# A change to a kernel

A Trainium2 kernel in Tile. Each change is traced through the code before it is run; then its result is given, and at the end why.

## The inputs

From the reference program:

~~~python
D_MODEL = 1024
BATCH = 1
SEQ = 256
DEPTH = 2
F32 = jnp.float32
GRID_W = 64
CTX_LEN = 256
EPS = 1e-6
LRU_WIDTH = D_MODEL // 2
LRU_BLOCKS = 8
LRU_BLOCK = LRU_WIDTH // LRU_BLOCKS
LRU_C = 8.0
CONV_W = 4
CONV_PAD = (2, 1)
GLA_HEADS = 4
GLA_DK = 64
GLA_DV = 128
GLA_KEY = GLA_HEADS * GLA_DK
GLA_VAL = GLA_HEADS * GLA_DV
GLA_RANK = 16
GLA_TAU = 16.0
GLA_CHUNK = 64
MIX_WIDTH = LRU_WIDTH + GLA_VAL
EVEN_SPLITS = (LRU_WIDTH, LRU_WIDTH, GLA_KEY, GLA_KEY, GLA_VAL, GLA_VAL, GLA_RANK, GLA_RANK)
EVEN_IN = sum(EVEN_SPLITS)
ATT_HEADS = 8
KV_HEADS = 2
Q_PER_KV = ATT_HEADS // KV_HEADS
HEAD_DIM = 128
ROPE_THETA = 10000.0
Q_BLOCK = 128
QKV_SPLITS = (ATT_HEADS * HEAD_DIM, KV_HEADS * HEAD_DIM, KV_HEADS * HEAD_DIM)
QKV_WIDTH = sum(QKV_SPLITS)
N_GROUPS = 4
EXPERTS_PER_GROUP = 4
N_EXPERTS = N_GROUPS * EXPERTS_PER_GROUP
EXPERT_HIDDEN = 512
TOP_K = 2
kernel_name = "hybrid_rglru_gla_gqa_hmoe_dit"
~~~

The reference program's inputs, by name, type and shape:

~~~text
x: float32 [1, 256, 1024]
c: float32 [1, 1024]
ctx: float32 [1, 256, 1024]
c_ctx: float32 [1024]
norm1: float32 [2, 1024]
norm2: float32 [2, 1024]
w_ada: float32 [2, 1024, 6144]
b_ada: float32 [2, 6144]
ev_w_in: float32 [1, 1024, 2592]
ev_conv_w: float32 [1, 4, 512]
ev_conv_b: float32 [1, 512]
ev_lru_wa: float32 [1, 2, 8, 64, 64]
ev_lru_ba: float32 [1, 2, 512]
ev_lru_wi: float32 [1, 2, 8, 64, 64]
ev_lru_bi: float32 [1, 2, 512]
ev_lru_lam: float32 [1, 2, 512]
ev_gla_wg: float32 [1, 2, 16, 256]
ev_gla_bg: float32 [1, 2, 256]
ev_gla_norm: float32 [1, 128]
ev_w_out: float32 [1, 1024, 1024]
od_w_qkv: float32 [1, 1024, 1536]
od_q_norm: float32 [1, 128]
od_k_norm: float32 [1, 128]
od_w_o: float32 [1, 1024, 1024]
moe_wg: float32 [2, 1024, 4]
moe_bg: float32 [2, 4]
moe_we: float32 [2, 1024, 16]
moe_be: float32 [2, 16]
moe_w1: float32 [2, 16, 1024, 512]
moe_w3: float32 [2, 16, 1024, 512]
moe_w2: float32 [2, 16, 512, 1024]
~~~

## The kernel

This version passes the check below. Parts that the changes do not touch are left out, as marked.

~~~python
from contextlib import ExitStack
import numpy as np
import concourse.bass as bass
import concourse.tile as tile
from concourse import mybir
from concourse._compat import with_exitstack
from concourse.masks import make_identity
F32 = mybir.dt.float32
F32R = mybir.dt.float32r
BF16 = mybir.dt.bfloat16
I32 = mybir.dt.int32
AF = mybir.ActivationFunctionType
ALU = mybir.AluOpType
AX = mybir.AxisListType
PSUM = bass.MemoryType.PSUM
DRAM = bass.MemoryType.DRAM
P = 128
D = 1024
KD = D // P
NTOK = 512
EPS = 1e-6
NE = 16
FAR = 16384.0
HEADS = 4
CH = 64
GELU_C = 0.7978845608028654
ADA_PER = 2
ADA_GAP = 8
N_TMP0 = 6
N_WIDE = 8
# ... lines 31 to 33 left out
X4 = 1
YB = 1
B1_ = 1
ATT_LAG = 2
N_ACC = 4
N_RAW = 4
N_SPLIT = 4
@with_exitstack
def backbone(ctx, tc, I, out, dbg=None):
    nc = tc.nc
    act, dve, pool, pe, sp = nc.scalar, nc.vector, nc.gpsimd, nc.tensor, nc.sync
    const = ctx.enter_context(tc.tile_pool(name="const", bufs=1))
    rt = ctx.enter_context(tc.tile_pool(name="rt", bufs=1))
    raw_p = ctx.enter_context(tc.tile_pool(name="raw", bufs=N_RAW))
    split_p = ctx.enter_context(tc.tile_pool(name="split", bufs=N_SPLIT))
    acc_p = ctx.enter_context(tc.tile_pool(name="acc", bufs=N_ACC, space=PSUM))
    aux_p = ctx.enter_context(tc.tile_pool(name="aux", bufs=3, space=PSUM))
    ada_p = ctx.enter_context(tc.tile_pool(name="ada", bufs=1, space=PSUM))
    dram = ctx.enter_context(tc.tile_pool(name="dram", bufs=1, space=DRAM))
    def D_(name, ap):
        if dbg is not None:
            dbg(name, ap)
    def acc():
        return acc_p.tile([P, 512], F32, tag="acc", name="acc")
    def aux():
        return aux_p.tile([P, 512], F32, tag="aux", name="aux")
    order, where = [], {}
    slots = [(raw_p, "raw")] * N_RAW
    def plan(key, src):
        where[key] = len(order)
        order.append((key, src))
    def plan_unit(name, w, b):
        for h in range(2):
            plan((name, b, h), w[b, :, h * 2048:(h + 1) * 2048])
    def ada_src(l, j, k):
        return I["w_ada"][l].rearrange("(p k) n -> p k n", k=KD)[:, k, j * 2048:(j + 1) * 2048]
    loaded = {}
    state = {"next": 0, "turn": 0, "high": True}
    class Pair:
        def __init__(self, *tiles):
            self.tiles = tiles
        def __getitem__(self, key):
            a, b = key[1].start, key[1].stop
            return self.tiles[a // 1024][:, a % 1024:(b - 1) % 1024 + 1]
    def pump(end):
        while state["next"] < min(len(order), end):
# ... lines 80 to 87 left out
            elif pl is split_p:
                r = Pair(*(pl.tile([P, 1024], F32R, tag=t, name="raw").bitcast(F32) for t in ("hi", "lo")))
                for n in range(2):
                    sp.dma_start(r.tiles[n], src[:, n * 1024:(n + 1) * 1024])
            else:
                r = pl.tile([P, 2048], F32, tag=tag, name="raw")
# ... lines 94 to 97 left out
    def feed(key):
        state["fed"] = where[key]
        pump(state["fed"] + len(slots))
        return loaded.pop(key)
    def more_slots(pl, n):
        slots[state["turn"]:state["turn"]] = [(pl, "raw")] * n
        pump(state["fed"] + 1 + len(slots))
# ... lines 105 to 116 left out
    def plan_ada(n):
        for a in ada_left[:n]:
            plan(("ada", *a), ada_src(*a))
        del ada_left[:n]
    plan_ada(ADA_GAP)
    def w13(n, l, e, h):
        w = I[("w1", "w3")[n]][l, e].rearrange("(p k) n -> p (k n)", k=KD)
        plan((n, l, e, h), w[:, h * 2048:(h + 1) * 2048])
    def w2_(l, e, h):
        w = I["w2"][l, e].rearrange("(p k) n -> p (k n)", k=4)
        plan((2, l, e, h), w[:, h * 2048:(h + 1) * 2048])
# ... lines 128 to 150 left out
    ident = const.tile([P, P], F32, name="ident")
    make_identity(nc, ident)
    cv = const.tile([P, KD, 2], F32, name="cv")
    sp.dma_start(cv, I["cvec"])
    n1c = const.tile([P, 2, KD], F32, name="n1c")
    sp.dma_start(n1c, I["n1c"])
    mod = [const.tile([P, 512], F32, name=f"mod{l}") for l in range(2)]
    for l in range(2):
        sp.dma_start(mod[l], I["bada"][l])
    cT = const.tile([P, KD, 42], F32, name="cT")
    pool.memset(cT, 0.0)
    ce = const.tile([P, KD, 2], F32, name="ce")
# ... lines 163 to 166 left out
    half_neg = const.tile([P, 16], F32, name="half_neg")
    pool.memset(half_neg, -0.5)
    def rsqrt(dst, ssum, n, scale):
        v = const.tile([P, n], F32, tag="rs_v", name="rs_v", bufs=3)
        dve.tensor_scalar(v, ssum, scale, EPS, op0=ALU.mult, op1=ALU.add)
        rsqrt_of(dst, v, n)
    def rsqrt_of(dst, v, n):
        t = const.tile([P, n], F32, tag="rs_t", name="rs_t", bufs=3)
        pool.tensor_tensor(dst, v, half_neg[:, 0:n], op=ALU.pow)
        dve.tensor_tensor(t, dst, dst, op=ALU.mult)
        dve.scalar_tensor_tensor(t, t, -0.5, v, op0=ALU.mult, op1=ALU.mult)
        dve.scalar_tensor_tensor(dst, t, 1.5, dst, op0=ALU.add, op1=ALU.mult)
    ada_ps = {}
    def ada_step(l, j, k):
        if k == 0:
            ada_ps["ps"] = ada_p.tile([P, 512], F32, tag="ada", name="ada")
        ps, b = ada_ps["ps"], 3 * l + j
        r = feed(("ada", l, j, k))
        for c in range(4):
            pe.matmul(ps[32 * c:32 * c + 32, :], cT[:, k, 10 - 2 * b:42 - 2 * b], r[:, c * 512:(c + 1) * 512],
                      start=(k == 0), stop=(k == KD - 1))
        if k == KD - 1:
            dve.tensor_tensor(mod[l], ps, mod[l], op=ALU.add)
    ada_todo = [(l, j, k) for l in range(2) for j in range(3) for k in range(KD)]
    def ada_go(n):
        for _ in range(min(n, len(ada_todo))):
            ada_step(*ada_todo.pop(0))
    def ada_cols(l):
# ... lines 195 to 199 left out
        A1 = const.tile([P, KD, 2], F32, name=f"A1{l}")
        B1 = const.tile([P, KD, 2], F32, name=f"B1{l}")
# ... lines 202 to 207 left out
    def rows(alloc, i, b, m, c, row_alloc=None):
        t = alloc("modc")
        pool.dma_start(t.rearrange("(c r) n -> c r n", r=32)[c:c + 2, 0, :],
                       m.rearrange("(c r) n -> c r n", r=32)[c:c + 2, 2 * b + i, :])
        out_ = []
        for h in range(2):
            r = (row_alloc or alloc)("row")
            pool.partition_broadcast(r, t[32 * (c + h):32 * (c + h) + 1, :])
            out_.append(r)
        return out_
    def rows_pe(alloc, i, b, m, c):
        out_ = []
        for h in range(2):
            ps, r = aux(), alloc("row")
            n = 32 * (c + h) + 2 * b + i
            pe.matmul(ps, ident[:, n:n + 1].to_broadcast([P, P]), m, start=True, stop=True)
            act.activation(r, ps, AF.Copy)
            out_.append(r)
        return out_
    def carve(wide):
        left = []
        def take(name):
            if not left:
                w = wide(name)
                left.extend(w[:, m, :] for m in range(4))
            return left.pop(0)
        return take
    def scale2(alloc, l):
        n2 = alloc("n2")
        sp.dma_start(n2, I["n2rows"][l])
        dve.scalar_tensor_tensor(n2, mod[l], 1.0, n2, op0=ALU.add, op1=ALU.mult)
        return n2
    def split(src, on_act=True):
        hi = split_p.tile([P, 1024], F32R, tag="hi", name="whi")
        lo = split_p.tile([P, 1024], F32R, tag="lo", name="wlo")
        with ExitStack() as high:
            if state["high"]:
                high.enter_context(tc.high_priority())
            if on_act:
                act.activation(hi, src, AF.Copy)
            else:
                dve.tensor_copy(hi, src)
            dve.tensor_tensor(lo, src, hi.bitcast(F32), op=ALU.subtract)
        return hi, lo
    def mm3(ps, a, b, first, last):
        pe.matmul(ps, a[0], b[0], start=first, stop=False)
        pe.matmul(ps, a[0], b[1], start=False, stop=False)
        pe.matmul(ps, a[1], b[0], start=False, stop=last)
    pending = []
    def flush():
        todo = list(pending)
        pending.clear()
        for f in todo:
            f()
    def unit_cols(name, b, hT, done, tokens_still, tiles=range(4), halves=(0, 1), after=None, on_act=True,
                  by_tile=False):
# ... lines 264 to 298 left out
    xres = const.tile([P, 4, D], F32, name="xres")
    def norm_T(hp, wide):
        ss = const.tile([P, 4], F32, name="ss1")
        rs = const.tile([P, 4], F32, name="rs1")
        hhi = hp.tile([P, KD, NTOK], F32R, tag="hhi", name="hhi")
        hlo = hp.tile([P, KD, NTOK], F32R, tag="hlo", name="hlo")
        for t in range(4):
            jk = split_p.tile([P, D], F32R, tag="hi", name="jk")
            act.activation(jk, xres[:, t, :], AF.Square, accum_out=ss[:, t:t + 1])
            rsqrt(rs[:, t:t + 1], ss[:, t:t + 1], 1, 1.0 / D)
        for t in range(4):
            dve.tensor_scalar(xres[:, t, :], xres[:, t, :], rs[:, t:t + 1], None, op0=ALU.mult)
        xts = []
        for k in range(KD):
            ps = aux()
            for t in range(4):
                pe.transpose(ps[:, t * P:(t + 1) * P], xres[:, t, k * P:(k + 1) * P], ident)
            if k % 4 == 0:
                xw = wide("xw")
# ... lines 318 to 329 left out
    rwt = rt.tile([P, 2, KD, 20], F32, name="rwt")
    rbt = rt.tile([P, 2, 20], F32, name="rbt")
    pri = rt.tile([P, 4], F32, name="pri")
    tri = rt.tile([P, 2, P], BF16, name="tri")
    iota = rt.tile([P, P], F32, name="iota")
    tid = rt.tile([P, 4], F32, name="tid")
    def load_router():
        sp.dma_start(rwt, I["rw"])
        sp.dma_start(rbt, I["rb"])
        sp.dma_start(pri, I["pri"])
        sp.dma_start(iota, I["iota"])
        sp.dma_start(tid, I["tid"])
        pool.memset(tri, 1.0)
        pool.affine_select(tri[:, 0, :], tri[:, 0, :], pattern=[[1, P]], compare_op=ALU.is_gt, fill=0.0,
                           base=0, channel_multiplier=-1)
    h2d = {l: dram.tile([(4, 2)[l] * P, D], F32, name=f"h2d{l}") for l in range(2)}
    yd = {l: dram.tile([2 * (4, 2)[l] * P, D], F32, name=f"yd{l}") for l in range(2)}
    def fetch_moe(l, d4, t, NT):
        ys = d4("ya"), d4("yb")
        for k, y in enumerate(ys):
            sp.dma_start(y, yd[l][(k * NT + t) * P:(k * NT + t + 1) * P, :])
        return ys
    def add_moe(l, ys, t, NT, g2):
        ya, yb = ys
        pool.tensor_tensor(ya, ya, yb, op=ALU.add)
        for n in range(2):
            sl = slice(n * 512, (n + 1) * 512)
            x = xres[:, 4 - NT + t, sl]
            dve.tensor_tensor(ya[:, sl], ya[:, sl], g2[n], op=ALU.mult)
            dve.tensor_tensor(x, x, ya[:, sl], op=ALU.add)
    class Route:
        pass
    ssq = rt.tile([P, 4, 2], F32, name="ssq")
    def square(t, n, jk):
        act.activation(jk, xres[:, t, n * 512:(n + 1) * 512], AF.Square, accum_out=ssq[:, t, n:n + 1])
        if n == 0:
            dve.tensor_scalar(ssq[:, t, 0:1], ssq[:, t, 0:1], 1.0 / D, EPS, op0=ALU.mult, op1=ALU.add)
        else:
            dve.scalar_tensor_tensor(ssq[:, t, 1:2], ssq[:, t, 1:2], 1.0 / D, ssq[:, t, 0:1],
                                     op0=ALU.mult, op1=ALU.add)
    def mod2(l, wide, tmp, streams):
        n2 = scale2(tmp, l)
        A2, B2 = {}, {}
        cut = carve(wide) if wide else tmp
        for i in streams:
            A2[i] = rows(tmp, i, 3 * l + 2, n2, 0, cut)
        for i in streams:
            B2[i] = rows(tmp, i, 3 * l + 1, mod[l], 2, cut)
        return A2, B2
    def route(l, NT, tmp, stream, h2_of, AB):
        R = Route()
        t0 = 4 - NT
        A2, B2 = AB
        pl = ada_p.tile([P, 512], F32, tag="ada", name="pl") if l else acc()
        R.h2 = {}
        def tile_(t):
            i = stream(t)
            x = xres[:, t0 + t, :]
            rs = rt.tile([P, 1], F32, tag=f"r2{t}", name="r2")
            rsqrt_of(rs, ssq[:, t0 + t, 1:2], 1)
            h2 = R.h2[t] = h2_of(t)
            hv = h2.rearrange("q (k p) -> q p k", k=KD)
            for n in range(2):
                a = tmp("xa2")
# ... lines 394 to 396 left out
            if l == 0:
                sp.dma_start(h2d[l][t * P:(t + 1) * P, :], h2)
        def logits(t):
            h2 = R.h2[t]
            for hf in range(2):
                ps = aux()
                for kk in range(4):
                    k = 4 * hf + kk
                    pe.transpose(ps[:, kk * P:(kk + 1) * P], h2[:, k * P:(k + 1) * P], ident)
                hT = tmp("h2T")
                act.activation(hT, ps, AF.Copy)
                for kk in range(4):
                    pe.matmul(pl[:, t * 20:(t + 1) * 20], hT[:, kk * P:(kk + 1) * P], rwt[:, l, 4 * hf + kk, :],
                              start=(hf + kk == 0), stop=(4 * hf + kk == 7))
        R.tile, R.logits = tile_, logits
        R.finish = lambda: route_end(R, l, NT, pl)
        return R
    def route_end(R, l, NT, pl):
        NTK = NT * P
        def st(name, *shape):
            return rt.tile([P, NT, *shape], F32, tag=name, name=name)
# ... lines 418 to 421 left out
        def bc(a, n=4):
            return a.to_broadcast([P, NT, n])
        def first_max(x, nm):
            m, eq, km, oh = st(nm + "m", 1), st(nm + "e", 4), st(nm + "k", 1), st(nm + "o", 4)
            dve.tensor_reduce(m, x, axis=AX.X, op=ALU.max)
            dve.tensor_tensor(eq, x, bc(m), op=ALU.is_equal)
            dve.tensor_tensor(eq, eq, pri3, op=ALU.mult)
            dve.tensor_reduce(km, eq, axis=AX.X, op=ALU.max)
            dve.tensor_tensor(oh, pri3, bc(km), op=ALU.is_equal)
            return m, oh
        gm, go = first_max(lg[:, :, 0:4], "g")
        ex, gs, es, tm = st("ex", 4), st("gs", 1), st("es", 4), st("tm", 4, 4)
# ... lines 434 to 443 left out
        M = [st(f"M{k}", 4, 4) for k in range(2)]
# ... lines 445 to 448 left out
        M = [m.rearrange("p t g e -> p t (g e)") for m in M]
        Mb = rt.tile([P, NT, NE], BF16, tag="Mb", name="Mb")
# ... lines 451 to 467 left out
        cnt = rt.tile([P, 1], F32, tag="cnt", name="cnt")
        R.cnt = rt.tile([P, 1], I32, tag="cnti", name="cnti")
        dve.tensor_reduce(cnt, pp[:, 64:64 + NE], axis=AX.X, op=ALU.max)
        dve.tensor_copy(R.cnt, cnt)
        def prepare():
            tp_ = st("tp_", NE)
            R.pk = [st(f"pk{k}", 1) for k in range(2)]
            R.vals = []
            for k in range(2):
                dve.tensor_tensor(tp_, M[k], pos, op=ALU.mult)
                dve.tensor_reduce(R.pk[k], tp_, axis=AX.X, op=ALU.add)
                v = rt.tile([P, NT, 3, NE], F32, tag=f"vals{k}", name=f"vals{k}")
                row = rt.tile([P, NT], F32, tag=f"dst{k}", name=f"dst{k}")
                dve.tensor_scalar(row, tid[:, 0:NT], float(k * NTK), None, op0=ALU.add)
                for n, s in enumerate((tid[:, 0:NT], row, wq[k].rearrange("p t o -> p (t o)"))):
                    dve.tensor_tensor(v[:, :, n, :], M[k], s.unsqueeze(2).to_broadcast([P, NT, NE]), op=ALU.mult)
                R.vals.append(v)
        def tables(base, nm):
            ps = aux()
            for n in range(2 * NT):
                t, k = n // 2, n % 2
                oh = rt.tile([P, P], F32, tag="oh", name="oh", bufs=2)
                dve.tensor_scalar(oh, iota, float(base), R.pk[k][:, t, :], op0=ALU.add, op1=ALU.is_equal)
                pe.matmul(ps[:, 0:48], oh, R.vals[k][:, t].rearrange("p a e -> p (a e)"),
                          start=(n == 0), stop=(n == 2 * NT - 1))
            w = rt.tile([P, NE], F32, tag=nm + "w", name=nm + "w")
            ix = rt.tile([P, 2 * NE], I32, tag=nm + "i", name=nm + "i")
            far = rt.tile([P, 2 * NE], F32, tag=nm + "f", name=nm + "f")
            dve.tensor_scalar(far, ps[:, 0:32], 0.0, FAR, op0=ALU.is_equal, op1=ALU.mult)
            dve.scalar_tensor_tensor(far, ps[:, 0:32], -1.0, far, op0=ALU.add, op1=ALU.add)
            dve.tensor_copy(ix, far)
            dve.tensor_copy(w, ps[:, 32:48])
            return ix, w
        R.M, R.pos, R.wq, R.prepare, R.tables = M, pos, wq, prepare, tables
        return R
    def gather(l, dst, idx):
        n = h2d[l].shape[0]
        pool.indirect_dma_start(out=dst, out_offset=None, in_=h2d[l],
                                in_offset=bass.IndirectOffsetOnAxis(ap=idx, axis=0),
                                bounds_check=n - 1, oob_is_err=False)
    def scatter(l, idx, src):
        n = yd[l].shape[0]
        pool.indirect_dma_start(out=yd[l], out_offset=bass.IndirectOffsetOnAxis(ap=idx, axis=0),
                                in_=src, in_offset=None, bounds_check=n - 1, oob_is_err=False)
    def spare(l, wk, d4, e, jx, jw, nb=2):
        ci = wk.tile([P, 2], I32, tag="ci", name="ci")
        cw = wk.tile([P, 1], F32, tag="cw", name="cw")
        dve.tensor_copy(ci[:, 0:1], jx[:, bass.ds(e, 1)])
        dve.tensor_copy(ci[:, 1:2], jx[:, bass.ds(e + NE, 1)])
        dve.tensor_copy(cw, jw[:, bass.ds(e, 1)])
        xg = d4("xgv")
        pool.memset(xg, 0.0)
        gather(l, xg, ci[:, 0:1])
        xT = d4("xTv")
        for hf in range(2):
            ps = aux()
            for kk in range(4):
                k = 4 * hf + kk
                pe.transpose(ps[:, kk * P:(kk + 1) * P], xg[:, k * P:(k + 1) * P], ident)
            act.activation(xT[:, hf * 512:(hf + 1) * 512], ps, AF.Copy)
        he = wk.tile([P, 4, P], F32, tag="he", name="hev", bufs=nb)
        for m in range(4):
            ps = aux()
            for n, w in enumerate((I["w1"], I["w3"])):
                wt = d4("wv")
                src = w[l, bass.ds(e, 1)].rearrange("o (p k) n -> (o p) k n", k=KD)
                sp.dma_start(wt.rearrange("p (k n) -> p k n", k=KD), src[:, :, m * P:(m + 1) * P])
                for k in range(KD):
                    pe.matmul(ps[:, n * P:(n + 1) * P], xT[:, k * P:(k + 1) * P], wt[:, k * P:(k + 1) * P],
                              start=(k == 0), stop=(k == KD - 1))
            sl = wk.tile([P, 512], F32, tag="sl", name="slv", bufs=nb)
            act.activation(sl[:, 0:P], ps[:, 0:P], AF.Silu)
            dve.tensor_tensor(he[:, m, :], sl[:, 0:P], ps[:, P:2 * P], op=ALU.mult)
        ps = aux()
        for k in range(4):
            pe.transpose(ps[:, k * P:(k + 1) * P], he[:, k, :], ident)
        hT = wk.tile([P, 512], F32, tag="sl", name="hTv", bufs=nb)
        act.activation(hT, ps, AF.Copy)
        y = d4("yv")
        for m in range(4):
            wt = d4("wv")
            src = I["w2"][l, bass.ds(e, 1)].rearrange("o (k p) n -> (o p) k n", p=P)
            sp.dma_start(wt.rearrange("p (k n) -> p k n", k=4), src[:, :, m * 256:(m + 1) * 256])
            ps = aux()
            for k in range(4):
                pe.matmul(ps[:, 0:256], hT[:, k * P:(k + 1) * P], wt[:, k * 256:(k + 1) * 256],
                          start=(k == 0), stop=(k == 3))
            act.activation(y[:, m * 256:(m + 1) * 256], ps[:, 0:256], AF.Copy, scale=cw)
        scatter(l, ci[:, 1:2], y)
    for t in range(4):
        src = I["ctx"] if t < 2 else I["x"]
        sp.dma_start(xres[:, t, :], src[(t % 2) * P:(t % 2 + 1) * P, :])
    pa = ExitStack()
    hp = pa.enter_context(tc.tile_pool(name="hp", bufs=1))
    tp = pa.enter_context(tc.tile_pool(name="tp", bufs=N_TMP0))
    wp = pa.enter_context(tc.tile_pool(name="wp", bufs=N_WIDE))
    def tmp(name="t"):
        return tp.tile([P, 512], F32, tag="t", name=name)
    def wide(name="w"):
        return wp.tile([P, 4, 512], F32, tag="w", name=name)
    hT = norm_T(hp, wide)
    pcol = const.tile([P, 4, 12], F32, name="pcol")
# ... lines 570 to 572 left out
    hb = const.tile([P, 4, 4], F32, name="hb")
    dve.tensor_scalar(hb, pcol[:, :, 5:9], 0.5, None, op0=ALU.mult)
    lam = pcol[:, :, 9:11]
    sp4, nsp4, e_, w_, w2s, s_ = (const.tile([P, 4, 2], F32, name=f"lam{n}") for n in range(6))
# ... lines 577 to 592 left out
    def take_xa(m, ps):
        act.activation(xa[:, m, :], ps, AF.Copy)
        v, o = (x[:, m, :].rearrange("p (s n) -> p s n", s=2) for x in (xa, u))
        dve.tensor_scalar(o, v, pcol[:, m, 2:3], pcol[:, m, 4:5], op0=ALU.mult, op1=ALU.add)
        for j in (0, 1, 3):
            a, b = max(0, 2 - j), 256 - max(0, j - 2)
            dve.scalar_tensor_tensor(o[:, :, a:b], v[:, :, a + j - 2:b + j - 2], pcol[:, m, j:j + 1], o[:, :, a:b],
                                     op0=ALU.mult, op1=ALU.add)
    hsum = {}
    def lru(d):
        th, a, b, q = (wide(n) for n in ("th", "a", "b", "q"))
        for m in range(4):
# ... lines 605 to 612 left out
            dve.scalar_tensor_tensor(b[:, m, :], b[:, m, :], 1.0, u[:, m, :], op0=ALU.add, op1=ALU.mult)
            pool.tensor_tensor(q[:, m, :], a[:, m, :], a[:, m, :], op=ALU.mult)
            dve.scalar_tensor_tensor(q[:, m, :], q[:, m, :], 1.0, th[:, m, :], op0=ALU.add, op1=ALU.mult)
        act.activation(q, q, AF.Sqrt, scale=0.25)
        for m in range(4):
            h, am, bm = th[:, m, :], a[:, m, :], b[:, m, :]
            (pool if m % 2 else dve).tensor_tensor(bm, bm, q[:, m, :], op=ALU.mult)
            if d == 0:
                dve.tensor_tensor_scan(h, am, bm, 0.0, op0=ALU.mult, op1=ALU.add)
            else:
                for s, init in ((0, 0.0), (256, h[:, 0:1])):
                    sl = slice(s, s + 256)
                    dve.tensor_tensor_scan(h[:, sl][:, ::-1], am[:, sl][:, ::-1], bm[:, sl][:, ::-1],
                                           init, op0=ALU.mult, op1=ALU.add)
                pool.tensor_tensor(hsum[0][:, m, :], hsum[0][:, m, :], h, op=ALU.add)
        if d == 0:
            hsum[0] = th
    unit_cols("w_in", 0, hT, take_xa, False)
    gbc = const.tile([P, 2, 2], F32, name="gbc")
    sp.dma_start(gbc, I["gbc"])
    gnb = const.tile([P, P], F32, name="gnb")
    sp.dma_start(gnb, I["gnb"])
    msk = const.tile([P, 2, P], I32, name="msk")
    sp.dma_start(msk, I["gmask"])
    wlr = hp.tile([P, KD, 32], F32, name="wlr")
# ... lines 638 to 641 left out
    zero = tmp("zero")
    pool.memset(zero, 0.0)
    for n in range(2):
        act.dma_start(yd[0][n * NTOK:(n + 1) * NTOK, :].rearrange("(p r) (c n) -> p (r c) n", p=P, n=512),
                     zero.unsqueeze(1).to_broadcast([P, 8, 512]))
    qk = wide("qk")
    def take_qk(m, ps):
        with tc.high_priority():
            act.activation(qk[:, m, :], ps, AF.Copy)
    unit_cols("w_in", 1, hT, take_qk, False, after=lambda: ada_go(ADA_PER))
    lru(1)
    plr = aux()
# ... lines 654 to 672 left out
    for d in range(2):
        smk.append(tmp("smk"))
        pool.memset(smk[d], 1.0)
        pool.memset(smk[d].rearrange("p (c i) -> p c i", i=CH)[:, :, (0, CH - 1)[d]:(1, CH)[d]], 0.0)
    for n in range(4):
        r = slice(None) if n < 2 else slice(None, None, -1)
# ... lines 679 to 682 left out
    dec = const.tile([P, 4, 8], F32, name="dec")
    for d in range(2):
# ... lines 685 to 692 left out
        act.activation(kg[:, dd, :], g[:, dd, :], AF.Exp, scale=-1.0 / 16)
        pool.tensor_tensor(kg[:, dd, :], kg[:, dd, :], qk[:, 2:4, :], op=ALU.mult)
        act.activation(qg[:, dd, :], g[:, dd, :], AF.Exp, scale=1.0 / 16)
        dve.scalar_tensor_tensor(qg[:, dd, :], qg[:, dd, :], 0.125, qk[:, 0:2, :], op0=ALU.mult, op1=ALU.mult)
    vt = wide("v")
    def take_v(m, ps):
        with tc.high_priority():
            act.activation(vt[:, m, :], ps, AF.Copy)
    unit_cols("w_in", 2, hT, take_v, True, after=lambda: ada_go(ADA_PER))
    kdT = wide("kdT")
    for n in range(4):
# ... lines 704 to 707 left out
    S = {}
    for d in range(2):
        seq = list(range(8)) if d == 0 else [3, 2, 1, 0, 7, 6, 5, 4]
        for ct in range(2):
            n4 = 2 * d + ct
            dsb = [aux(), aux()]
            for c in seq[:-1]:
                pr, t = c % 2, c // 2
                row = slice(pr * CH, (pr + 1) * CH)
                for hp_ in range(2):
                    h = 2 * ct + hp_
                    pe.matmul(dsb[pr][hp_ * CH:(hp_ + 1) * CH, t * P:(t + 1) * P],
                              kdT[row, n4, t * P + hp_ * CH:t * P + (hp_ + 1) * CH],
                              vt[row, t, h * P:(h + 1) * P], start=True, stop=True)
            st = xres[:, n4, :].rearrange("p (c e) -> p c e", c=8)
            for n, c in enumerate(seq[:-1]):
                nx = seq[n + 1]
# ... lines 725 to 732 left out
    def take_r(m, ps):
        th = sg[:, m, :]
        act.activation(th, ps, AF.Tanh, scale=0.5)
        dve.scalar_tensor_tensor(th, th, 1.0, ps, op0=ALU.add, op1=ALU.mult)
        th3 = th.rearrange("p (h e) -> p h e", h=4)
        dve.scalar_tensor_tensor(th3, th3, 0.5, gnb.unsqueeze(1).to_broadcast([P, 4, P]),
                                 op0=ALU.mult, op1=ALU.mult)
    unit_cols("w_in", 3, hT, take_r, True, after=lambda: ada_go(ADA_PER))
    oss = const.tile([P, 16], F32, name="oss")
    ors = const.tile([P, 16], F32, name="ors")
    ob = wide("ob")
    half = [slice(pr * CH, (pr + 1) * CH) for pr in range(2)]
    for tpr in range(2):
        at = {}
        for d in range(2):
            ps = [aux(), aux()]
            for ti in range(2):
                tok = slice((2 * tpr + ti) * P, (2 * tpr + ti + 1) * P)
                for ct in range(2):
                    for pr, row in enumerate(half):
                        pe.matmul(ps[pr][:, (2 * ti + ct) * P:(2 * ti + ct + 1) * P],
                                  kg[row, 2 * d + ct, tok], qg[row, 2 * d + ct, tok], start=True, stop=True)
            for pr in range(2):
                a = at[d, pr] = tmp("at")
                pool.memset(a, 0.0)
                dve.copy_predicated(a.rearrange("p (n i) -> p n i", n=4),
                                    msk[:, d:d + 1, :].to_broadcast([P, 4, P]),
                                    ps[pr].rearrange("p (n i) -> p n i", n=4))
        ps = [aux(), aux()]
        for ti in range(2):
            t = 2 * tpr + ti
            for ct in range(2):
# ... lines 765 to 770 left out
                for cp in range(2):
                    c = 2 * t + cp
                    dirs = [d for d in range(2) if c != (0, 3)[d]]
                    for d in dirs:
                        for pr, row in enumerate(half):
                            pe.matmul(ps[pr][half[cp], reg], qg[row, 2 * d + ct, c * CH:(c + 1) * CH],
                                      S[d, ct][row, c, :], start=False, stop=(d == dirs[-1]))
        for pr in range(2):
            o, jk = ob[:, 2 * tpr + pr, :], tmp("jk")
# ... lines 780 to 786 left out
    mhi = hp.tile([P, KD, NTOK], F32R, tag="hhi", name="mhi")
    mlo = hp.tile([P, KD, NTOK], F32R, tag="hlo", name="mlo")
# ... lines 789 to 798 left out
    def take_ga(m, ps):
        x2, x3 = tmp("ga2"), tmp("ga3")
        act.activation(x2, ps, AF.Square)
        dve.tensor_scalar(x2, x2, 0.044715, 1.0, op0=ALU.mult, op1=ALU.add)
        dve.tensor_tensor(x3, x2, ps, op=ALU.mult)
        act.activation(x3, x3, AF.Tanh, scale=GELU_C)
        dve.scalar_tensor_tensor(x3, x3, 1.0, ps, op0=ALU.add, op1=ALU.mult)
        dve.scalar_tensor_tensor(ya[:, m, :], x3, 0.5, ya[:, m, :], op0=ALU.mult, op1=ALU.mult)
    unit_cols("w_in", 4, hT, take_ga, False, after=lambda: ada_go(ADA_PER))
    for b in range(4):
        ps = aux()
# ... lines 810 to 817 left out
    for t in range(4):
        src = I["ctx"] if t < 2 else I["x"]
        pool.dma_start(xres[:, t, :], src[(t % 2) * P:(t % 2 + 1) * P, :])
    cut = carve(wide)
    g1 = [rows(tmp, i, 1, mod[0], 0, cut) for i in range(2)]
    AB = mod2(0, wide, tmp, (0, 1))
    h2x = {}
    def h2_of(t):
        if t % 2 == 0:
            h2x[t // 2] = wide("h2x").rearrange("p m n -> p (m n)").rearrange("p (t d) -> p t d", t=2)
        return h2x[t // 2][:, t % 2, :]
    for n in range(2):
        if n == 1:
            R = route(0, 4, tmp, lambda t: int(t < 2), h2_of, AB)
        def add_res(t, ps, n=n):
            y = tmp("y")
            sl = slice(n * 512, (n + 1) * 512)
            dve.tensor_tensor(y, ps, g1[int(t < 2)][n], op=ALU.mult)
            dve.tensor_tensor(xres[:, t, sl], xres[:, t, sl], y, op=ALU.add)
            square(t, n, y)
            if n == 1:
                R.tile(t)
                pending.append(lambda: R.logits(t))
        unit_cols("w_out", n, (mhi, mlo), add_res, True, halves=(1, 0), by_tile=(n == 1))
    ada_go(ADA_GAP)
    flush()
    for t in range(4):
        D_(f"x1{t}", xres[:, t, :])
    R.finish()
    pa.close()
    raw2_p = ctx.enter_context(tc.tile_pool(name="raw2", bufs=N_RAW2, side="right", reuse_waits="tile"))
    more_slots(raw2_p, N_RAW2)
    pm = ExitStack()
    wk = pm.enter_context(tc.tile_pool(name="wk", bufs=2, reuse_waits="tile"))
    def d4(name):
        return wk.tile([P, D], F32, tag="d4", name=name, bufs=9)
    R.prepare()
    ix, wgt = R.tables(0, "t0")
    def rowt(name):
        return wk.tile([P, 512], F32, tag="g2", name=name, bufs=4)
    xs, hs = {}, {}
    y_junk = [wk.tile([P, 512], F32, name=f"jk{n}", bufs=1) for n in range(2)]
    def prep_x(e):
        xg = d4("xg")
        if e < 5:
            pool.memset(xg, 0.0)
        gather(0, xg, ix[:, e:e + 1])
        xh = wk.tile([P, KD, P], F32R, tag="xh", name="xh")
        xl = wk.tile([P, KD, P], F32R, tag="xl", name="xl")
# ... lines 867 to 875 left out
    def hidden(e, n, h):
        if h == 0:
            hs[e, n] = acc()
        raw = feed((n, 0, e, h))
        xh, xl = xs[e]
        for q in range(2):
            wh, wl = split(raw[:, q * 1024:(q + 1) * 1024])
            for kk in range(2):
                k = 4 * h + 2 * q + kk
                mm3(hs[e, n], (xh[:, k, :], xl[:, k, :]), [x[:, kk * 512:(kk + 1) * 512] for x in (wh, wl)],
                    k == 0, k == KD - 1)
    state["high"] = False
    back = wk.tile([P, 512], F32, name="back", bufs=1)
    def last_tokens():
        v = [rt.tile([P, 4, 1], F32, tag=f"lt{n}", name="lt") for n in range(4)]
# ... lines 891 to 899 left out
        for t in range(4):
            ow = rt.tile([P, P], F32, tag="oh", name="ow", bufs=2)
# ... lines 902 to 905 left out
    prep_x(1)
    rv = nc.values_load(R.cnt[0:1, 0:1], min_val=0, max_val=NTOK)
    with tc.If(rv > P):
        for base in range(P, NTOK, P):
            jx, jw = R.tables(base, "tv")
            with tc.For_i(0, NE, 1) as e:
                spare(0, wk, d4, e, jx, jw)
    hidden(0, 0, 0)
    for e in range(NE):
        hidden(e, 0, 1)
        state["high"] = True
        sl = wk.tile([P, 512], F32, tag="sl", name="sl")
        act.activation(sl, hs[e, 0], AF.Silu)
        hidden(e, 1, 0)
        if e == NE - 1:
            parts = [fetch_moe(0, d4, t, 4) for t in range(4)]
        hidden(e, 1, 1)
        he = wk.tile([P, 4, P], F32, tag="he", name="he")
        dve.tensor_tensor(he.rearrange("q k p -> q p k"), sl.rearrange("q (p k) -> q p k", k=4),
                          hs[e, 1].rearrange("q (p k) -> q p k", k=4), op=ALU.mult)
        ps = aux()
        for k in range(4):
            pe.transpose(ps[:, k * P:(k + 1) * P], he[:, k, :], ident)
        hh = wk.tile([P, 512], F32R, tag="hh", name="hh")
        hl = wk.tile([P, 512], F32R, tag="hl", name="hl")
# ... lines 931 to 934 left out
        py = [acc(), acc()]
        for h in range(2):
            raw = feed((2, 0, e, h))
            for q in range(2):
# ... lines 939 to 941 left out
                for n in range(2):
                    ws = slice(n * 512, (n + 1) * 512)
                    mm3(py[n], (hh[:, ks], hl[:, ks]), (wh[:, ws], wl[:, ws]), k == 0, k == 3)
        if e + 2 < NE:
            prep_x(e + 2)
# ... lines 947 to 949 left out
        if e == 4:
            g2 = [rows_pe(rowt, i, 2, mod[0], 2) for i in range(2)]
        if e < NE - 1:
            y = d4("y")
            for n in range(2):
                act.activation(y[:, n * 512:(n + 1) * 512], py[n], AF.Copy, scale=wgt[:, e:e + 1])
            scatter(0, ix[:, NE + e:NE + e + 1], y)
    for t in range(4):
        add_moe(0, parts[t], t, 4, g2[int(t < 2)])
    for i, tiles in ((1, (0, 1)), (0, (2, 3))):
        y = d4("yl")
        for n in range(2):
            dve.tensor_tensor(y[:, n * 512:(n + 1) * 512], py[n], g2[i][n], op=ALU.mult)
        for t in tiles:
            for n in range(2):
                sl = slice(n * 512, (n + 1) * 512)
                ps = (acc, aux)[n]()
                pe.matmul(ps, back[:, t * P:(t + 1) * P], y[:, sl], start=True, stop=True)
                dve.tensor_tensor(xres[:, t, sl], xres[:, t, sl], ps, op=ALU.add)
                square(t, n, y_junk[n])
    ada_go(KD)
    pm.close()
    for t in range(4):
        D_(f"x2{t}", xres[:, t, :])
    pb = ExitStack()
    hp1 = pb.enter_context(tc.tile_pool(name="hp1", bufs=1, reuse_waits="tile"))
    px = ExitStack()
    xp = px.enter_context(tc.tile_pool(name="xn", bufs=4, reuse_waits="tile"))
    rope = hp1.tile([P, 2, 2, 64], F32, name="rope")
    act.dma_start(rope, I["rope"])
    qkn = hp1.tile([P, 2, P], F32, name="qkn")
    act.dma_start(qkn, I["qkn"])
    raw3_p = ctx.enter_context(tc.tile_pool(name="raw3", bufs=2, side="right", reuse_waits="tile"))
    hs1 = [[pl.tile([P, KD, 256], F32R, tag=(t, "raw")[n], name="h1") for n, pl in enumerate((hp1, raw3_p))]
           for t in ("hhi", "hlo")]
    A1, B1 = A1B1
    for s, tiles in ((1, (0, 1)), (0, (2, 3))):
        xn = {}
        for t in tiles:
            rs = rt.tile([P, 1], F32, tag=f"r1{t}", name="r1")
            rsqrt_of(rs, ssq[:, t, 1:2], 1)
            xn[t] = xp.tile([P, D], F32, tag="xn", name="xn")
            dve.tensor_scalar(xn[t], xres[:, t, :], rs, None, op0=ALU.mult)
        for k2 in range(0, KD, 2):
            ps = aux()
# ... lines 995 to 998 left out
            for k in (k2, k2 + 1):
                v = xp.tile([P, 256], F32, tag="v", name="v")
# ... lines 1001 to 1006 left out
        def __init__(self, tiles):
            self.tiles = tiles
        def __getitem__(self, key):
            _, k, t = key
            return self.tiles[t.start // 256][:, k, t.start % 256:(t.stop - 1) % 256 + 1]
    hT = [Tokens(x) for x in hs1]
    px.close()
    tp1 = pb.enter_context(tc.tile_pool(name="tp1", bufs=N_TMP1, reuse_waits="tile"))
    def tmp1(name="t"):
        return tp1.tile([P, 512], F32, tag="t", name=name)
    def heads(raw, w, n, t):
        hs_ = hp1.tile([P, n], F32, tag="hs", name="hs", bufs=4)
        rs = hp1.tile([P, n], F32, tag="hr", name="hr", bufs=4)
# ... lines 1020 to 1036 left out
        dve.tensor_tensor(a4[:, :, 1, :], x1, si, op=ALU.mult)
        pool.tensor_tensor(b4[:, :, 0, :], x2, si, op=ALU.mult)
        pool.tensor_tensor(b4[:, :, 1, :], x2, co, op=ALU.mult)
        dve.tensor_tensor(z4[:, :, 0, :], a4[:, :, 0, :], b4[:, :, 0, :], op=ALU.subtract)
        dve.tensor_tensor(z4[:, :, 1, :], a4[:, :, 1, :], b4[:, :, 1, :], op=ALU.add)
        return z
    kT = hp1.tile([P, 2, 512], F32, name="kT")
    vv = hp1.tile([P, 4, 256], F32, name="vv")
    def take_kv(t, ps):
        act.activation(vv[:, t, :], ps[:, 256:512], AF.Copy)
        z = heads(ps[:, 0:256], 1, 2, t)
        def turn():
            pt = aux()
            for g in range(2):
                pe.transpose(pt[:, g * P:(g + 1) * P], z[:, g * P:(g + 1) * P], ident)
            act.activation(kT[:, :, t * P:(t + 1) * P], pt[:, 0:256].rearrange("p (g n) -> p g n", g=2), AF.Copy)
        pending.append(turn)
    unit_cols("w_qkv", 2, hT, take_kv, True, by_tile=True)
    qT = {}
    def take_q(b):
        def f(t, ps):
            z = heads(ps, 0, 4, t)
            def turn():
                pt = aux()
                for h in range(4):
                    pe.transpose(pt[:, h * P:(h + 1) * P], z[:, h * P:(h + 1) * P], ident)
                qT[b, t] = hp1.tile([P, 512], F32, name=f"qT{b}{t}")
                act.activation(qT[b, t], pt, AF.Copy)
            pending.append(turn)
        return f
    for b in range(2):
# ... lines 1068 to 1071 left out
    ohi = hp1.tile([P, KD, 256], F32R, tag="hhi", name="ohi")
    olo = hp1.tile([P, KD, 256], F32R, tag="hlo", name="olo")
    SC = float(P) ** -0.5
    prob, pT = {}, {}
    def scores(h, t):
        ps = acc()
        pe.matmul(ps, qT[h // 4, t][:, (h % 4) * P:(h % 4 + 1) * P], kT[:, h // 4, :], start=True, stop=True)
        mx = hp1.tile([P, 1], F32, tag="mx", name="mx", bufs=4)
        sm = hp1.tile([P, 1], F32, tag="sm", name="sm", bufs=4)
        dve.tensor_reduce(mx, ps, axis=AX.X, op=ALU.max)
        dve.tensor_scalar(mx, mx, -SC, None, op0=ALU.mult)
        p = prob[h, t] = tmp1("p")
        act.activation(p, ps, AF.Exp, scale=SC, bias=mx, accum_out=sm)
        dve.reciprocal(sm, sm)
        dve.tensor_scalar(p, p, sm, None, op0=ALU.mult)
    def values(h, t):
        g, p = h // 4, prob.pop((h, t))
        pt = aux()
        for k in range(4):
# ... lines 1091 to 1096 left out
        if t == 3:
            def out_():
                po = acc()
                q = pT.pop(h)
                for k in range(4):
                    pe.matmul(po[:, 0:256], vv[:, k, g * P:(g + 1) * P], q[k // 2][:, (k % 2) * 256:(k % 2 + 1) * 256],
                              start=(k == 0), stop=(k == 3))
                act.activation(ohi[:, h, :], po[:, 0:256], AF.Copy)
                dve.tensor_tensor(olo[:, h, :], po[:, 0:256], ohi[:, h, :].bitcast(F32), op=ALU.subtract)
            pending.append(out_)
    items = [(h, t) for h in range(8) for t in (2, 3)]
    for n in range(ATT_LAG):
        scores(*items[n])
    for n, it in enumerate(items):
        if n + ATT_LAG < len(items):
            scores(*items[n + ATT_LAG])
        flush()
        values(*it)
        ada_go(1)
        if n == KD:
            g1 = rows(tmp1, 0, 4, mod[1], 0)
            AB = mod2(1, None, tmp1, (0,))
    flush()
    for n in range(2):
        if n == 1:
            R = route(1, 2, tmp1, lambda t: 0, lambda t: xres[:, t, :], AB)
        def add_res1(t, ps, n=n):
            y = tmp1("y")
            x = xres[:, 2 + t, n * 512:(n + 1) * 512]
            dve.tensor_tensor(y, ps, g1[n], op=ALU.mult)
            dve.tensor_tensor(x, x, y, op=ALU.add)
            square(2 + t, n, y)
            if n == 1:
                R.tile(t)
                pending.append(lambda: R.logits(t))
        unit_cols("w_o", n, (ohi, olo), add_res1, True, (0, 1), by_tile=True)
    flush()
    R.finish()
    pb.close()
    raw4_p = ctx.enter_context(tc.tile_pool(name="raw4", bufs=N_RAW4, side="right", reuse_waits="tile"))
    more_slots(raw4_p, N_RAW4)
    more_slots(split_p, N_SPLIT)
    pm = ExitStack()
    wk0 = pm.enter_context(tc.tile_pool(name="wk0", bufs=1, reuse_waits="tile"))
    HC = P // 2
    def rowt1(name):
        return wk0.tile([P, 512], F32, tag="g2", name=name, bufs=2)
    h2s = [wk0.tile([P, 2, D], F32R, name=f"h2{n}") for n in ("hi", "lo")]
    for t in range(2):
        act.activation(h2s[0][:, t, :], R.h2[t], AF.Copy)
        pool.tensor_tensor(h2s[1][:, t, :], R.h2[t], h2s[0][:, t, :].bitcast(F32), op=ALU.subtract)
    rv = nc.values_load(R.cnt[0:1, 0:1], min_val=0, max_val=2 * P)
    with tc.If(rv > HC):
        ws = ExitStack()
        wk = ws.enter_context(tc.tile_pool(name="wks", bufs=2, reuse_waits="tile"))
        def d4b(name):
            return wk.tile([P, D], F32, tag="d4", name=name, bufs=4)
        z = d4b("z")
        pool.memset(z, 0.0)
        for t in range(4):
            pool.dma_start(yd[1][t * P:(t + 1) * P, :], z)
        for t in range(2):
            pool.dma_start(h2d[1][t * P:(t + 1) * P, :], R.h2[t])
        R.prepare()
        for base in range(HC, 2 * P, P):
            jx, jw = R.tables(base, "tv")
            with tc.For_i(0, NE, 1) as e:
                spare(1, wk, d4b, e, jx, jw)
        g2 = rows_pe(lambda name: wk.tile([P, 512], F32, tag=("he", "sl")[name == "row"], name=name), 0, 5, mod[1], 2)
        for t in range(2):
            add_moe(1, fetch_moe(1, d4b, t, 2), t, 2, g2)
        ws.close()
    wk = pm.enter_context(tc.tile_pool(name="wk1", bufs=1, reuse_waits="tile"))
    slots[state["turn"]:state["turn"]] = [(xres[:, 0:2, :].rearrange("p t d -> p (t d)"), "")]
    mt = rt.tile([P, 2, NE], F32, name="mt")
    pm_ = rt.tile([P, 2, NE], F32, name="pm_")
    wt = rt.tile([P, 2, NE], F32, name="wt")
    tw = rt.tile([P, 2, NE], F32, name="tw")
    dve.tensor_tensor(mt, R.M[0], R.M[1], op=ALU.add)
    dve.scalar_tensor_tensor(pm_, R.pos, 1.0, mt, op0=ALU.add, op1=ALU.mult)
    dve.tensor_scalar(pm_, pm_, -1.0, None, op0=ALU.add)
    for k in range(2):
        dst = wt if k == 0 else tw
        dve.tensor_tensor(dst, R.M[k], R.wq[k].to_broadcast([P, 2, NE]), op=ALU.mult)
    dve.tensor_tensor(wt, wt, tw, op=ALU.add)
    xT, OH = {}, {}
    def gather_quad(q, bank):
        x = wk.tile([P, KD, 2 * P], F32, tag="x4", name="x4", bufs=X4)
        es = slice(4 * q, 4 * q + 4)
        oh = OH[q] = wk.tile([P, 2, 4, HC], F32R, tag="oh", name="oh")
        for t in range(2):
            dve.tensor_tensor(oh[:, t], iota[:, 0:HC].unsqueeze(1).to_broadcast([P, 4, HC]),
                              pm_[:, t, es].unsqueeze(2).to_broadcast([P, 4, HC]), op=ALU.is_equal)
        for k2 in range(0, KD, 2):
            ps = bank()
            for k in (k2, k2 + 1):
                for t in range(2):
                    for n in range(2):
                        pe.matmul(ps[:, (k - k2) * 256:(k - k2 + 1) * 256], h2s[n][:, t, k * P:(k + 1) * P],
                                  oh[:, t].rearrange("p e s -> p (e s)"), start=(t + n == 0), stop=(t + n == 2))
            act.activation(x[:, k2:k2 + 2, :].rearrange("p k n -> p (k n)"), ps, AF.Copy)
        for o in range(2):
            xT[2 * q + o] = x[:, :, o * P:(o + 1) * P]
    def weigh_pair(p):
        ow, es = wk.tile([P, 2, 2, HC], F32, tag="ow", name="ow", bufs=2), slice(2 * p, 2 * p + 2)
        for t in range(2):
            pool.tensor_tensor(ow[:, t], OH[p // 2][:, t, 2 * (p % 2):2 * (p % 2) + 2, :].bitcast(F32),
                               wt[:, t, es].unsqueeze(2).to_broadcast([P, 2, HC]), op=ALU.mult)
        return ow
    def bank1():
        return ada_p.tile([P, 512], F32, tag="ada", name="gat")
    gather_quad(0, acc)
    total = [[acc() for n in range(2)] for t in range(2)]
    def both(ps, p, lhsT, raws, sl, first, last):
        for o in range(2):
            pe.matmul(ps[o * HC:(o + 1) * HC, :], lhsT[:, o * HC:(o + 1) * HC], raws[o][:, sl], start=first, stop=last)
    for p in range(NE // 2):
        ow = weigh_pair(p)
        ps_ = [aux(), aux()]
        for n in range(2):
            for h in range(2):
                raws = [feed((n, 1, 2 * p + o, h)) for o in range(2)]
                for kk in range(4):
                    k = 4 * h + kk
                    both(ps_[n], p, xT[p][:, k, :], raws, slice(kk * 512, (kk + 1) * 512), k == 0, k == KD - 1)
        sl = wk.tile([P, 512], F32, tag="sl", name="sl", bufs=B1_)
        act.activation(sl, ps_[0], AF.Silu)
        he = wk.tile([P, 4, P], F32, tag="he", name="he", bufs=B1_)
        dve.tensor_tensor(he.rearrange("q k p -> q p k"), sl.rearrange("q (p k) -> q p k", k=4),
                          ps_[1].rearrange("q (p k) -> q p k", k=4), op=ALU.mult)
        ps = ada_p.tile([P, 512], F32, tag="ada", name="heT")
        for k in range(4):
            pe.transpose(ps[:, k * P:(k + 1) * P], he[:, k, :], ident)
        hT_ = wk.tile([P, 512], F32, tag="hT", name="hT", bufs=B1_)
        act.activation(hT_, ps, AF.Copy)
        ps = ada_p.tile([P, 512], F32, tag="ada", name="cT")
        for t in range(2):
            pe.transpose(ps[:, t * P:(t + 1) * P], ow[:, t].rearrange("p e s -> p (e s)"), ident)
        ct_ = wk.tile([P, 256], F32, tag="ct", name="ct")
        act.activation(ct_, ps[:, 0:256], AF.Copy)
        if p % 2 and p + 1 < NE // 2:
            gather_quad((p + 1) // 2, bank1)
        if p == 4:
            g2 = rows_pe(rowt1, 0, 5, mod[1], 2)
        py = [aux(), aux()]
        for h in range(2):
            raws = [feed((2, 1, 2 * p + o, h)) for o in range(2)]
            for n in range(2):
                for kk in range(2):
                    k = 2 * h + kk
                    both(py[n], p, hT_[:, k * P:(k + 1) * P], raws,
                         slice(kk * D + n * 512, kk * D + (n + 1) * 512), k == 0, k == 3)
        y = wk.tile([P, D], F32, tag="y", name="y", bufs=YB)
        for n in range(2):
            dve.tensor_copy(y[:, n * 512:(n + 1) * 512], py[n])
        for n in range(2):
            for t in range(2):
                pe.matmul(total[t][n], ct_[:, t * P:(t + 1) * P], y[:, n * 512:(n + 1) * 512],
                          start=(p == 0), stop=(p == NE // 2 - 1))
    for n in range(2):
        for t in range(2):
            sl = slice(n * 512, (n + 1) * 512)
            y = wk.tile([P, 512], F32, tag=("sl", "he")[t], name="yo")
            x = xres[:, 2 + t, sl]
            dve.tensor_tensor(y, total[t][n], g2[n], op=ALU.mult)
            pool.tensor_tensor(x, x, y, op=ALU.add)
            sp.dma_start(out[0, t * P:(t + 1) * P, sl], x)
    pm.close()
_OUT_SHAPE = (1, 256, 1024)
def _layout(i):
# ... lines 1267 to 1283 left out
    def units(w, cols):
        w = w.reshape(KD, P, -1).transpose(1, 0, 2)
        return np.stack([w[:, :, c:c + 512].reshape(P, KD * 512) for c in cols])
# ... lines 1287 to 1317 left out
    same = j // CH == q // CH
# ... lines 1319 to 1331 left out
def kernel(**inputs):
    import concourse.bacc as bacc
    from concourse.bass_utils import run_bass_kernel_spmd
    feeds = _layout({k: np.asarray(v) for k, v in inputs.items()})
    nc = bacc.Bacc("TRN2", target_bir_lowering=False, num_devices=1)
    aps = {k: nc.dram_tensor(f"in_{k}_dram", v.shape, mybir.dt.from_np(v.dtype), kind="ExternalInput").ap()
           for k, v in feeds.items()}
    out = nc.dram_tensor("out_0_dram", _OUT_SHAPE, F32, kind="ExternalOutput").ap()
    with tile.TileContext(nc) as tc:
        backbone(tc, aps, out)
    r = run_bass_kernel_spmd(nc, [{f"in_{k}_dram": v for k, v in feeds.items()}], core_ids=[0])
    return r.results[0]["out_0_dram"]
~~~

## The check

Each version is built for the chip and then run in the instruction-level simulator with its race detector on. The run must end, and the outputs must be finite and agree with the reference within bounds. A version can fail by a data race, a semaphore race, a deadlock, NaN or inf, wrong values, a read of memory that it has not written, or a refusal by the build. The simulator fills memory that was never written with NaN and refuses most reads of bytes that still belong to an earlier tile. Tile gives a tile its slot at its first write; tiles of one tag take their slots in the order in which the code first writes them, while other ready work may be reordered; a deadlock over slots is found when the kernel is built.

## Change 1, to the kernel above

~~~diff
--- before.py
+++ after.py
@@ -1140,34 +1140,11 @@
     wk0 = pm.enter_context(tc.tile_pool(name="wk0", bufs=1, reuse_waits="tile"))
     HC = P // 2
     def rowt1(name):
-        return wk0.tile([P, 512], F32, tag="g2", name=name, bufs=2)
+        return wk.tile([P, 512], F32, tag="g2", name=name, bufs=2)
     h2s = [wk0.tile([P, 2, D], F32R, name=f"h2{n}") for n in ("hi", "lo")]
     for t in range(2):
         act.activation(h2s[0][:, t, :], R.h2[t], AF.Copy)
         pool.tensor_tensor(h2s[1][:, t, :], R.h2[t], h2s[0][:, t, :].bitcast(F32), op=ALU.subtract)
-    rv = nc.values_load(R.cnt[0:1, 0:1], min_val=0, max_val=2 * P)
-    with tc.If(rv > HC):
-        ws = ExitStack()
-        wk = ws.enter_context(tc.tile_pool(name="wks", bufs=2, reuse_waits="tile"))
-        def d4b(name):
-            return wk.tile([P, D], F32, tag="d4", name=name, bufs=4)
-        z = d4b("z")
-        pool.memset(z, 0.0)
-        for t in range(4):
-            pool.dma_start(yd[1][t * P:(t + 1) * P, :], z)
-        for t in range(2):
-            pool.dma_start(h2d[1][t * P:(t + 1) * P, :], R.h2[t])
-        R.prepare()
-        for base in range(HC, 2 * P, P):
-            jx, jw = R.tables(base, "tv")
-            with tc.For_i(0, NE, 1) as e:
-                spare(1, wk, d4b, e, jx, jw)
-        g2 = rows_pe(lambda name: wk.tile([P, 512], F32, tag=("he", "sl")[name == "row"], name=name), 0, 5, mod[1], 2)
-        for t in range(2):
-            add_moe(1, fetch_moe(1, d4b, t, 2), t, 2, g2)
-        ws.close()
-    wk = pm.enter_context(tc.tile_pool(name="wk1", bufs=1, reuse_waits="tile"))
-    slots[state["turn"]:state["turn"]] = [(xres[:, 0:2, :].rearrange("p t d -> p (t d)"), "")]
     mt = rt.tile([P, 2, NE], F32, name="mt")
     pm_ = rt.tile([P, 2, NE], F32, name="pm_")
     wt = rt.tile([P, 2, NE], F32, name="wt")
@@ -1181,9 +1158,9 @@
     dve.tensor_tensor(wt, wt, tw, op=ALU.add)
     xT, OH = {}, {}
     def gather_quad(q, bank):
-        x = wk.tile([P, KD, 2 * P], F32, tag="x4", name="x4", bufs=X4)
+        x = wk0.tile([P, KD, 2 * P], F32, tag="x4", name="x4")
         es = slice(4 * q, 4 * q + 4)
-        oh = OH[q] = wk.tile([P, 2, 4, HC], F32R, tag="oh", name="oh")
+        oh = OH[q] = wk0.tile([P, 2, 4, HC], F32R, tag="oh", name="oh", bufs=2)
         for t in range(2):
             dve.tensor_tensor(oh[:, t], iota[:, 0:HC].unsqueeze(1).to_broadcast([P, 4, HC]),
                               pm_[:, t, es].unsqueeze(2).to_broadcast([P, 4, HC]), op=ALU.is_equal)
@@ -1207,6 +1184,30 @@
         return ada_p.tile([P, 512], F32, tag="ada", name="gat")
     gather_quad(0, acc)
     total = [[acc() for n in range(2)] for t in range(2)]
+    rv = nc.values_load(R.cnt[0:1, 0:1], min_val=0, max_val=2 * P)
+    with tc.If(rv > HC):
+        ws = ExitStack()
+        wk = ws.enter_context(tc.tile_pool(name="wks", bufs=1, reuse_waits="tile"))
+        def d4b(name):
+            return wk.tile([P, D], F32, tag="d4", name=name, bufs=3)
+        z = d4b("z")
+        pool.memset(z, 0.0)
+        for t in range(4):
+            pool.dma_start(yd[1][t * P:(t + 1) * P, :], z)
+        for t in range(2):
+            pool.dma_start(h2d[1][t * P:(t + 1) * P, :], R.h2[t])
+        R.prepare()
+        for base in range(HC, 2 * P, P):
+            jx, jw = R.tables(base, "tv")
+            with tc.For_i(0, NE, 1) as e:
+                spare(1, wk, d4b, e, jx, jw, 1)
+        tags = ["he", "sl"]
+        g2 = rows_pe(lambda name: wk.tile([P, 512], F32, tag=tags.pop(), name=name), 0, 5, mod[1], 2)
+        for t in range(2):
+            add_moe(1, fetch_moe(1, d4b, t, 2), t, 2, g2)
+        ws.close()
+    wk = pm.enter_context(tc.tile_pool(name="wk1", bufs=1, reuse_waits="tile"))
+    slots[state["turn"]:state["turn"]] = [(xres[:, 0:2, :].rearrange("p t d -> p (t d)"), "")]
     def both(ps, p, lhsT, raws, sl, first, last):
         for o in range(2):
             pe.matmul(ps[o * HC:(o + 1) * HC, :], lhsT[:, o * HC:(o + 1) * HC], raws[o][:, sl], start=first, stop=last)
~~~

### Trace

1. Hunks in the diff's order.
   - `rowt1` takes its two 512-column rows (tag `g2`) from `wk` instead of `wk0`.
   - The `values_load`, the whole `tc.If(rv > HC)` block, the opening of `wk1` and the `slots` insertion of `xres[:, 0:2, :]` leave their place ahead of `mt`.
   - `gather_quad` takes `x4` from `wk0` (pool default of one buffer) and `oh` from `wk0` with `bufs=2`.
   - The removed lines return after `gather_quad(0, acc)` and `total`. Pool `wks` has `bufs=1`, `d4` has 3 slots, `spare` gets `nb=1`, and `g2` in the block uses `tags.pop()`.

2. Names. When is `wk` read in `rowt1`? It is a local of `backbone` read at call time. The only call is `rows_pe(rowt1, 0, 5, mod[1], 2)` at `p == 4`, after `wk = pm.enter_context(tc.tile_pool(name="wk1"...` ran, so it gets `wk1`, which is open until `pm.close()`. `gather_quad(0, acc)` now runs while `wk` still names a layer-0 pool that has been closed. Does it touch that pool? Its two allocations say `wk0.tile`, so it does not. `weigh_pair` uses `wk`, but is first called in the `p` loop. The lambda in the block sees `wks`.

3. `tags = ["he", "sl"]`. `rows_pe` calls `alloc("row")` once per half, so twice: the first pop gives `sl`, the second `he`. In `wks` those tags hold [P, 512] and [P, 4, P] fp32, both 2048 bytes a partition, with one buffer each. The two rows are live together through `add_moe`. The old lambda chose `sl` both times; with two tags each row has its own slot. The earlier holders, `hev` and `hTv` of the last `spare`, are read inside the loop and finished there.

4. `d4b` with 3 slots, one trip of `spare`.
   - `xgv` takes slot 0 (memset, gather) and `xTv` slot 1. After the second transpose group `xgv` is free.
   - The eight `wv` tiles of the hidden half then turn over slots 0 and 2 while `xTv` holds slot 1. For m=0: w1 in slot 2, w3 in slot 0. m=1 waits for the eight matmuls that read the old tile; those need only `xTv` and that tile.
   - Middle trip m=2 is the same. After m=3 `xTv` is free.
   - Down projection: first writes in code order are `wv`, then `yv` (the activation of m=0), then `wv` three times. `yv` holds one slot and `wv` turns over two.
   Can `yv` be stuck? It needs one free slot among three when only the first down `wv` need be held, and all earlier tiles have readers ahead of it in code order. No cycle. A strict rotation would put a `wv` on `xTv`'s slot, but the 4-slot version would meet that at its third rotated `wv` as well; slots come from a free pool.

5. Rest of the block with 3 slots. `z` is memset and read by four DMAs before the first `xgv`, and it never comes back. `fetch_moe(1, d4b, 0, 2)` takes two slots; `add_moe` for t=0 frees both after its adds. For t=1 the second tile takes a slot that the t=0 work has freed; that work was written earlier. No wait runs backward.

6. `nb=1` in `spare`. `slv` for m=0 is written by `act.activation(sl[:, 0:P], ...)` and read by the `he` multiply. m=1 waits for that read, and so on to m=3. `hTv` shares tag `sl` and waits for the m=3 multiply, which nothing of `hTv` holds up. `hev` is written four times as one tile and read by four transposes. `ci` and `cw` drop to one buffer each; both are written at the trip's start and last read by `scatter` and the scaled Copy, and the loop's back edge is a full barrier. This costs overlap only.

7. Data moved across the block. `mt`, `pm_`, `wt`, `tw` now precede it, reading `R.M`, `R.pos`, `R.wq`. Does the block change those? `prepare` writes `tp_`, `pk`, `vals`, `dst`; `tables` writes rt tags `oh`, `tvw`, `tvi`, `tvf`. None of them is an input of the moved arithmetic, nor one of its tags. The rt `oh` is another pool's tag than `wk0`'s `oh`. `h2s` was made before in both versions; `iota` is only read.

8. `R.h2[t]` is `xres[:, t, :]` for layer 1. The block still sends it to `h2d[1]`, and a weight load may overwrite those bytes once the slot is in `slots`. That insertion still follows the block, and no `feed` or `more_slots` lies between the old and new place, so `state["turn"]` is unchanged. The body of `pump` is partly left out, but its call order does not move. `add_moe` writes `xres[:, 2 + t, ...]`, read only by the closing loop.

9. PSUM. `gather_quad(0, acc)` fills four `acc` banks and evacuates each through `act.activation`. `total` makes four `acc` tiles, but they get slots at their first matmul, at `p == 0` after the block. In the block only `aux` (3 banks) is used: `tables`, `spare`, `rows_pe`. No group is left open across the block: each gather bank ends with `stop=(t + n == 2)`. Each 256-column group starts with `start=(t + n == 0)` and finishes before the next begins in that bank; the Trainium skill says a later `first_mm` clears only bits, not data, so the finished first half stays.

10. Lifetimes in `wk0`. `x4` of quad 0 is written before the block and read at p=0 and p=1. Quad 1 is written at p=1 after the hidden matmuls of p=1; quads 2 and 3 come at p=3 and p=5. One buffer suffices, as each write waits for matmuls already issued. `OH[0]` is read by `weigh_pair(0)` and `weigh_pair(1)`, both before quad 1 writes; two buffers only loosen this.

11. SBUF. During the block before: `wk0` 16384 + 4096, `wks` 16384 + 4096 + 4096 + about 128, in all about 45184 bytes. After: `wk0` 16384 + 8192 + 4096 = 28672, `wks` 12288 + 2048 + 2048 + about 64 = 16448, in all 45120. In the main loop after: 28672 + `wk1` (g2 4096, ow 2048, sl, he and hT 6144, ct 1024, y 4096 = 17408) = 46080. That is 896 bytes above the earlier peak of this stage. The absolute total cannot be formed, since `N_RAW2`, `N_RAW4` and parts of const and rt are left out; growth is small.

12. Late allocation in `wk0`: quads 1 to 3 ask for `oh` and `x4` after `wk1` opens. Both tags were already used at quad 0. The old version even introduced tag `g2` of `wk0` at `p == 4`, later than `wk1`. Nothing new is asked of the pool.

13. Weighing. Values, order and slot counts all close; the branch computes the same sums from the same tables. The riskiest new access is the single-buffered `x4` and the `OH[0]` data living across the conditional; that closes on `wk0` staying open beneath `wks` and on no write to those tags inside the block. The remaining doubt is the 896 extra bytes in the last stage, a possible refusal for space. A pass is forecast.

Verdict before the run: it passes the check (chance of passing: 86 in 100).

### Result

The version passed the check.

## Why change 1 passed

A near version deadlocked:

~~~text
DeadlockException: Deadlock detected!
Tile yb_7902 (needed by I-7904, InstDMACopy from kernel.py::350) is waiting for a slot of tag 'd4' of pool 'wks' (bufs=3); all of that tag's slots are held by row_7894, row_7898, ya_7901.
If the tiles on a line above must be live at the same time, raise bufs= for their tag or give some of them another tag.
  line 1340, in kernel: with tile.TileContext(nc) as tc:
~~~

From that version to this one:

~~~diff
--- before.py
+++ after.py
@@ -1202,5 +1202,6 @@
             with tc.For_i(0, NE, 1) as e:
                 spare(1, wk, d4b, e, jx, jw, 1)
-        g2 = rows_pe(lambda name: wk.tile([P, 512], F32, tag="d4" , name=name, bufs=3), 0, 5, mod[1], 2)
+        tags = ["he", "sl"]
+        g2 = rows_pe(lambda name: wk.tile([P, 512], F32, tag=tags.pop(), name=name), 0, 5, mod[1], 2)
         for t in range(2):
             add_moe(1, fetch_moe(1, d4b, t, 2), t, 2, g2)
~~~

The tightest place is the end of the moved block, where tag `d4` of `wks` has only three slots. `fetch_moe(1, d4b, t, 2)` takes `ya` and `yb` together, since `add_moe` first runs `pool.tensor_tensor(ya, ya, yb, op=ALU.add)`. Both `g2` rows must also survive until `add_moe` for t=1.

The passing version draws those rows with `tags.pop()`: the first row in `sl`, the second in `he`, one 2048-byte slot each. Their earlier holders, `hTv` and `hev`, have their last readers inside `spare`. That leaves `d4` with two live tiles in three slots.

The near version put the rows in `tag="d4"`. Two rows and `ya` fill the tag, exactly the message's `row_7894, row_7898, ya_7901`, and `yb_7902` waits. `ya` cannot be released before the add that needs `yb`, and the rows cannot be released before multiplications behind that add. Four live tiles against three slots is a cycle.

The rule comes from the message: tiles live at the same time need that many slots of their tag, or other tags. Tile found this while building, so no program reached a chip.

The trace in hindsight. The forecast was right. Steps 3 and 5 decided it: the rows lie in two separate one-slot tags, and `d4` carries only `ya` and `yb`. Step 4 is false where it says the 4-slot version would meet `xTv`'s slot "at its third rotated `wv` as well". After `xgv` and `xTv`, a strict rotation over four slots gives the next two to `wv`, the third `wv` gets `xgv`'s slot, and the fourth gets `xTv`'s; the third is right only for three slots. The result settles step 11's space doubt: 46080 against 45184 bytes, 896 more, still fits, though the absolute total was not formed. Step 8 rested partly on the left-out body of `pump`.

To carry over. When a tag's `bufs` is cut or a helper's tiles move to another tag, count every tile of that tag still awaiting a later reader at the next allocation, including rows held across a loop such as `g2`.
